# A change to a kernel

A Trainium2 kernel in raw Bass. Each change is traced through the code before it is run; then its result is given, and at the end why.

## The inputs

From the reference program:

~~~python
D_MODEL = 2048
BATCH = 1
SEQ = 256
DEPTH = 2
EXPAND = 2
D_INNER = EXPAND * D_MODEL
PLE_DIM = 256
N_MIXERS = 2
POOL_WINDOWS = (2, 4, 8, 16)
N_POOL_GROUPS = len(POOL_WINDOWS)
POOL_GROUP_DIM = D_INNER // N_POOL_GROUPS
LRU_HEADS = 16
LRU_BLOCK = D_INNER // LRU_HEADS
CONV_WIDTH = 4
LRU_C = 8.0
RMS_EPS = 1e-6
N_POOL_LAYERS = (DEPTH + 1) // 2
N_LRU_LAYERS = DEPTH // 2
MLA_HEADS = 8
MLA_NOPE = 128
MLA_ROPE = 64
MLA_QK = MLA_NOPE + MLA_ROPE
MLA_V = 128
MLA_Q_RANK = 512
MLA_KV_RANK = 512
MLA_WIDTH = MLA_HEADS * MLA_V
ROPE_THETA = 10000.0
Q_BLOCK = 128
SGU_GROUPS = 8
SGU_CHUNK = 128
SGU_WIDTH = 1024
SGU_GROUP_DIM = SGU_WIDTH // SGU_GROUPS
GLA_HEADS = 4
GLA_DK = 128
GLA_DV = 256
GLA_GATE_RANK = 16
GLA_TAU = 16.0
GLA_CHUNK = 128
GLA_WIDTH = GLA_HEADS * GLA_DV
N_BRANCH = 3
BRANCH_WIDTH = 1024
EPS = 1e-6
IN_COLS = sum(IN_SIZES)
IN_SPLITS = tuple(int(c) for c in np.cumsum(IN_SIZES)[:-1])
_drawn_inputs = setup_inputs
def setup_inputs(seed=0):
    out = dict(first_inputs(seed))
    for name, value in second_inputs(seed + 1).items():
        if name != "x":
            out[name + "_2"] = value
    return out
def setup_inputs(seed=0):
    import zlib
    import numpy as np
    out = dict(_drawn_inputs(seed))
    spreads = {}
    factors = {'conv_b': 3.203,
     'lru_ba': 8.0,
     'lru_bx': 8.0,
     'g_ple_in': 3.72,
     'norm_g_2': 8.0,
     'mla_cq_norm_2': 8.0,
     'mla_ckv_norm_2': 8.0,
     'mla_w_uq_2': 3.654,
     'mla_q_norm_2': 8.0,
     'mla_k_norm_2': 8.0,
     'sgu_v_norm_2': 8.0,
     'sgu_b_s_2': 8.0,
     'gla_w_a2_2': 5.455,
     'gla_b_a_2': 8.0,
     'gla_o_norm_2': 8.0}
    for name, (base, spread) in spreads.items():
        noise = np.random.default_rng([zlib.crc32(name.encode()), seed]).standard_normal(out[name].shape)
        drawn = base * np.exp(spread * noise) if base else spread * noise
        out[name] = __import__('jax').numpy.asarray(drawn.astype(out[name].dtype))
    for name, factor in factors.items():
        out[name] = (out[name] * factor).astype(out[name].dtype)
    return out
~~~

## The kernel

This version passes the check below. Parts that the changes do not touch are left out, as marked.

~~~python
from contextlib import ExitStack
import numpy as np
import concourse.bass as bass
from concourse import mybir
P = 128
HALF = P // 2
T = 256
D = 2048
DI = 4096
ND = D // P
NI = DI // P
PLE = 256
# ... lines 13 to 18 left out
FED = ("window", "gate", "conv", "gqk")
BY_TOKEN = ("gv", "uv", "vb")
CHUNKS = ((0, 1), (1, 2), (2, 4), (4, 8), (8, 12), (12, 16))
SETTLED = {(0, "window", 2): "enter", (0, "pooled", 1): "enter", (0, "silu", 0): "enter", (0, "squared", 1): "enter",
           (0, "gate", 2): "ple", (1, "conv", 2): "enter", (1, "squared", 1): "enter", (1, "gate", 2): "ple",
# ... lines 24 to 43 left out
F32 = mybir.dt.float32
# ... lines 45 to 81 left out
        self.sem, self.steps = sem, 0
    def link(self, eng, ins):
        ins.then_inc(self.sem, 1)
        self.steps += 1
        eng.wait_ge(self.sem, self.steps)
# ... lines 87 to 95 left out
def wait(eng, sem, value):
    if value > 0:
        eng.wait_ge(sem, value)
CHANNELS = (
    [(f"g_pre{l}", ND) for l in range(2)] + [(f"g_post{l}", ND) for l in range(2)]
    + [(f"g_ple_in{l}", ND) for l in range(2)] + [(f"g_ple_out{l}", ND) for l in range(2)]
    + [("pool_b", NI), ("pool_scale", NI)] + [(f"conv_w{k}", NI) for k in range(TAPS)]
    + [("conv_b", NI), ("lru_ba", NI), ("lru_bx", NI), ("lru_L", NI)]
# ... lines 104 to 109 stand in the diff
    COLUMN[_name] = _at
# ... lines 111 to 117 stand in the diff
    _at += _n
N_TABLES = _at
def build(nc, weights, x_in, p_in, channels, inv_counts, tables, positions, w_a2, w_s, b_s, x_scratch,
          out):
    with ExitStack() as ctx:
        def sb(name, shape, dt=F32, into=ctx):
            return into.enter_context(nc.sbuf_tensor(name, shape, dt))
        def sem(name):
            return ctx.enter_context(nc.semaphore(name))
# ... lines 127 to 137 left out
        rstd_r = sb("rstd_r", [P, T])
        rms = sb("rms", [P, T])
        mean_d = sb("mean_d", [P, P])
        power = sb("power", [P, 6])
        ones_col, eps_col, eps4_col, eps128_col = (power[:, 2:3], power[:, 3:4], power[:, 1:2],
# ... lines 143 to 201 left out
        ms_bank = ctx.enter_context(nc.psum_tensor("ms_bank", [P, 2 * T], F32))
# ... lines 203 to 213 left out
        x_updated, x_hi, x_sq, xs_ready = sem("x_updated"), sem("x_hi"), sem("x_sq"), sem("xs_ready")
        ms_ready, root_ready, rstd_ready = (sem("ms_ready"),
                                                      sem("root_ready"), sem("rstd_ready"))
# ... lines 217 to 229 left out
            sem("gla_out"), sem("gla_sq"), sem("gla_normed"))
        att_qsq, att_rsq, att_qms, att_root, att_diag, att_spread, att_krstd, att_read, att_rep, att_roped = (
            sem("att_qsq"), sem("att_rsq"), sem("att_qms"), sem("att_root"), sem("att_diag"),
            sem("att_spread"), sem("att_krstd"), sem("att_read"),
# ... lines 234 to 239 stand in the diff
            sem("att_probs"), sem("att_turned"), sem("att_pt"), sem("att_o"), sem("att_done"))
        sgu_sum, sgu_var, sgu_rstd, sgu_w, sgu_mix, sgu_read, sgu_in, sgu_scaled = (
            sem("sgu_sum"), sem("sgu_var"), sem("sgu_rstd"), sem("sgu_w"), sem("sgu_mix"),
            sem("sgu_read"), sem("sgu_in"), sem("sgu_scaled"))
        act_chain = Chain(sem("act_chain"))
        dve_chain, pool_chain = Chain(sem("dve_chain")), Chain(sem("pool_chain"))
        def col(name, m, n=1):
            c = COLUMN[name]
            return chan[:, c + m:c + m + n]
# ... lines 249 to 259 left out
        for layer in range(2):
# ... lines 261 to 276 left out
            stage("gate", [Product(ND, from_xs) for _ in range(4)], ND // 4, "t q p")
# ... lines 278 to 319 left out
        norms = {}
        for l in range(2):
            for which in ("enter", "out", "ple", "gate"):
                norms[l, which] = len(norms)
        for l in (2, 3):
            for which in ["enter", "cq", "ckv"] + [f"gla{h}" for h in range(G_HEADS)]:
                norms[l, which] = len(norms)
# ... lines 327 to 353 left out
        READ = {"D": dve_read, "A": act_read}
# ... lines 355 to 399 left out
        def _(sp):
            def load(n, slot):
                if n >= n_units:
                    return
                wait(sp, lo_done, n - SLOTS + 1)
# ... lines 405 to 427 left out
        def _(pe):
# ... lines 429 to 464 left out
            def settle(norm_of, slot, tile, moving):
                pe.wait_ge(root_ready, norms[norm_of] + 1)
# ... lines 467 to 494 left out
            def mean_square(l, which, source):
                wait(pe, root_ready, norms[l, which])
# ... lines 497 to 499 left out
                ins.then_inc(ms_ready, 1)
            def first_unit(s, operand, ready, tile_of):
                w_of = [slice(c * P, (c + 1) * P) for c in range(UNIT_TILES)]
                bank_of = [product_bank(s, j // 4, j % 4) for k, j in tile_of]
                pe.wait_ge(x_hi, 1)
# ... lines 505 to 521 left out
            def first_turn(s, operand, ready, after_unit):
# ... lines 523 to 527 left out
                for u in range(s.units * width // 4):
# ... lines 529 to 536 left out
                    if led:
                        pe.wait_ge(x_hi, 2 * s.layer * ND + 1)
                        for half in (slice(0, T), slice(T, 2 * T)):
                            for c, (k, j) in enumerate(tile_of):
                                bank, w = product_bank(s, j // 4, j % 4), slice(c * P, (c + 1) * P)
                                nc.tensor.matmul(bank, w_hi[:, slot, w], operand[:, k, half],
                                                 start=(j < 4 and half.start == 0), stop=False,
                                                 skip_group_check=True)
                            if half.start == 0:
                                ready(0)
                    for c, (k, j) in enumerate([] if led else tile_of):
# ... lines 548 to 552 left out
                        nc.tensor.matmul(bank, w_hi[:, slot, w], operand[:, k, T:2 * T], start=False, stop=False,
                                         skip_group_check=True)
# ... lines 555 to 569 left out
            def keep_warm(count):
                for _ in range(count):
                    nc.tensor.matmul(pm[:, 0, 0:P], mean_d[:, :], mean_d[:, :], start=True, stop=True)
            def token_column(source):
                for tb in range(2):
                    ins = nc.tensor.matmul(ms_bank[:, T + tb:T + tb + 1], source[:, tb * P:(tb + 1) * P],
                                           tab[:, TABLE["ident"]][:, 0:1], start=(tb == 0), stop=(tb == 1),
                                           skip_group_check=True)
# ... lines 578 to 585 left out
            def gla_scored(c, n):
# ... lines 587 to 599 left out
                if half:
                    nc.tensor.matmul(pm[:, 1, 3 * P:4 * P], g_d[n % 2][:, 3, 0:P], g_q[:, 3, P:2 * P],
                                     start=True, stop=True)
                    wait(pe, gla_normed, c * G_HEADS + h)
# ... lines 604 to 621 left out
            def gla(c):
# ... lines 623 to 626 left out
                wait(pe, att_done, c * A_HEADS)
                pe.wait_ge(rstd_ready, norms[c + 2, "enter"] + 1)
# ... lines 629 to 636 left out
            def gla_results(c):
                for h in range(G_HEADS):
# ... lines 639 to 645 left out
                    if h == 0:
                        yield 23
                        pe.wait_ge(rstd_ready, norms[c + 2, "ckv"] + 1)
                        pe.wait_ge(root_ready, norms[c + 2, "gla0"] + 1)
# ... lines 650 to 687 left out
            def attention_spread(c, r):
# ... lines 689 to 692 left out
                for h in range(4):
                    row = 32 * h + 2 + r
                    for part in range(2):
                        ins = nc.tensor.matmul(pm[:, h // 2, (h % 2) * T:(h % 2 + 1) * T],
                                               ident_r[:, row:row + 1].broadcast_to([P, P]), rows_r[:, part, :],
                                               start=(part == 0), stop=(part == 1))
                ins.then_inc(att_spread, 1)
            def attention_scores(c, h):
# ... lines 701 to 707 left out
                for tb in range(2):
                    keys = slice(0, (tb + 1) * P)
                    o_ = pm[:, 0, 0:P] if tb == 0 else pm[:, 0, P:3 * P]
                    tok = slice(tb * P, (tb + 1) * P)
# ... lines 712 to 714 left out
            def attention_turn(c, h):
                g = c * A_HEADS + h
                pe.wait_ge(att_probs, g + 1)
                wait(pe, att_pt, g)
                for t in range(3):
                    ins = nc.tensor.transpose(pm[:, 1, t * P:(t + 1) * P],
                                              probs[h % 2][:, t * P:(t + 1) * P],
                                              tab[:, TABLE["ident"]])
                ins.then_inc(att_turned, 1)
            def attention_output(c, h):
                g = c * A_HEADS + h
                pe.wait_ge(att_pt, g + 1)
                wait(pe, att_done, g)
                v0, v1 = (a_v[:, b, h * P:(h + 1) * P] for b in range(2))
                nc.tensor.matmul(pm[:, 2, 0:T], v0, probs_t[:, 0:T], start=True, stop=False, skip_group_check=True)
                nc.tensor.matmul(pm[:, 2, P:T], v1, probs_t[:, T:T + P], start=False, stop=True,
                                 skip_group_check=True).then_inc(att_o, 1)
            def attention(c):
# ... lines 733 to 742 left out
                nc.tensor.matmul(pm[:, 0, T:2 * T], tab[:, TABLE["rep2"]], ka, start=True, stop=True)\
# ... lines 744 to 757 left out
            keep_warm(12)
            pe.wait_ge(consts_ready, 1)
            feeds = 0
            for n, s in enumerate(stages):
                l = s.layer
                ready = after = None
                if s.fed:
                    if l == 3:
                        pe.wait_ge(att_done, A_HEADS)
                    fed_turn(s, feeds, "ple" if s.name == "gate" else "enter")
                    feeds += 1
# ... lines 769 to 800 left out
                if s.name == "gate":
                    pe.wait_ge(*read_of(s, 3, 0))
                    keep_warm(4)
                    pe.wait_ge(root_ready, norms[l, "gate"])
                    for j, (a, made, at) in enumerate(((acc[:, :], pool_done, s.end["p"]),
# ... lines 806 to 814 stand in the diff
        @block.scalar
        def _(sc):
            def split_hi(n, slot, free):
                if n >= n_units:
                    return
                sc.wait_ge(raw_in[slot], (n - slot) * 4 + 16)
                wait(sc, pe_mark, free)
                nc.scalar.activation(w_hi[:, slot, :], raw[:, slot, :], ACT.Copy).then_inc(hi_done, 1)
            def hi_tiles(f, gain, chunk):
# ... lines 824 to 830 left out
                for k in range(k0, k1):
                    nc.scalar.activation(xs[:, k, 0:T], x_buf[:, k, :], ACT.Copy, scale=col(gain, k))\
                        .then_inc(x_hi, 1)
# ... lines 834 to 844 left out
            def fed_turn(s, f, gain):
# ... lines 846 to 848 left out
                if f == 0:
                    hi_tiles(f, gain, 0)
                    for first_, (ready_, made) in enumerate(((raw_half, half_hi), (raw_in[0], hi_done))):
                        w = slice(first_ * UNIT // 2, (first_ + 1) * UNIT // 2)
                        sc.wait_ge(ready_, 16)
                        nc.scalar.activation(w_hi[:, 0, w], raw[:, 0, w], ACT.Copy).then_inc(made, 1)
# ... lines 855 to 879 left out
                elif f < 5:
                    if s.name != "gate":
# ... lines 882 to 886 left out
                    if s.name == "gate":
# ... lines 888 to 908 left out
                for u in range(8, 2 * s.units):
# ... lines 910 to 912 left out
                    if u == (15 if f in LATE_SUMS else 14):
                        root(s.layer, "ple" if s.name == "gate" else "enter")
            def root(l, which, width=D, eps=eps_col):
                q = norms[l, which]
                sc.wait_ge(ms_ready, q + 1)
# ... lines 918 to 923 stand in the diff
                    .then_inc(scaled, 1)
            def rope_tables():
                sc.wait_ge(rope_arg, 1)
                nc.scalar.activation(rope_sin[:], sq[:], ACT.Sin).then_inc(rope_done, 1)
                nc.scalar.activation(rope_cos[:], acc_kv[:], ACT.Sin).then_inc(rope_done, 1)
            def latent_norms(c):
                yield 17
                root(c + 2, "cq", RANK)
                yield 19
                root(c + 2, "ckv", RANK)
# ... lines 934 to 938 left out
            def gla(c):
# ... lines 940 to 945 left out
                nc.scalar.activation(g_e, g_e, ACT.Ln, bias=ones_col).then_inc(gla_exp, 1)
# ... lines 947 to 953 left out
            def gla_results(c):
                for h in range(G_HEADS):
# ... lines 956 to 960 left out
                    root(c + 2, f"gla{h}", 2 * P, eps128_col)
            def spatial_gate(c):
# ... lines 963 to 971 left out
                for tb in range(2):
                    yield 53 + tb
                    if tb == 0:
                        sc.wait_ge(sgu_rstd, c + 1)
                    ins = nc.scalar.activation(s_v[tb], s_v[tb], ACT.Copy, scale=s_rstd[:, tb:tb + 1])
                ins.then_inc(sgu_scaled, 1)
            def attention(c):
                for r in range(4):
# ... lines 980 to 982 left out
                    wait(sc, att_qms, 4 * c + r)
# ... lines 984 to 987 left out
                nc.scalar.activation(root_rows, pm[:, 2, 0:T], ACT.Sqrt, scale=1.0 / QK, bias=eps_col)\
# ... lines 989 to 996 left out
                for r in range(2):
                    yield 75 + 2 * r
                    sc.wait_ge(att_spread, 2 * c + r + 1)
                    for b in range(2):
                        at = 4 * r + 2 * b
                        nc.scalar.activation(k_rstd[:, at:at + 2, :].rearrange("p a b -> p (a b)"),
                                             pm[:, b, :], ACT.Copy).then_inc(att_krstd, 1)
                for h in range(A_HEADS + 2):
                    g = c * A_HEADS + h
                    if h >= 2:
                        yield 80 + 3 * h
                        sc.wait_ge(att_o, g - 1)
                        nc.scalar.activation(q_buf[:, h - 2, :], pm[:, 2, 0:T], ACT.Copy).then_inc(att_done, 1)
                    yield 81 + 3 * h if h else 80
                    if 1 <= h <= A_HEADS:
                        sc.wait_ge(att_turned, g)
                        nc.scalar.activation(probs_t[:], pm[:, 1, 0:3 * P], ACT.Copy).then_inc(att_pt, 1)
                    if h < A_HEADS:
                        sc.wait_ge(att_max, g + 1)
                        for tb in range(2):
                            span = slice(0, P) if tb == 0 else slice(P, 3 * P)
                            nc.scalar.activation(probs[h % 2][:, span], att_s[h % 2][:, span], ACT.Exp,
                                                 scale=q_scale_of(tb, h),
                                                 bias=s_bias[:, h % 2, tb:tb + 1],
                                                 accum_out=s_sum[:, h % 2, tb:tb + 1])\
# ... lines 1022 to 1026 left out
            nc.scalar.activation(power[:, 5:6], mean_d[:, 0:1], ACT.Copy)
            sc.wait_ge(gain_in, 16)
            feeds = gelus = 0
            side = None
            for n, s in enumerate(stages):
# ... lines 1032 to 1038 stand in the diff
                             f"norm_g{l - 2}")
                    feeds += 1
                if s.name == "conv":
                    sc.dma_start(x_scratch, x_buf).then_inc(x_saved, 16)
                if s.name == "pooled":
                    nc.scalar.activation(tiny[:, 1, :], col("lru_L", 0, NI), ACT.Abs).then_inc(decay_e, 1)
# ... lines 1045 to 1055 left out
                def head(i, h):
                    m = i * 8 + 2 * h
                    t = i * 4 + h
                    for j in range(4):
                        sc.wait_ge(pe_mark, product_end(s, i, 6 * h + j))
                        if j == 0:
                            wait(sc, lru_y, t - 1)
                        nc.scalar.activation(lru_act[h % 2][:, j, :], product_bank(s, i, 6 * h + j), ACT.Tanh, scale=0.5,
                                             bias=half_b[:, j // 2, m + j % 2:m + j % 2 + 1])\
# ... lines 1065 to 1072 left out
                def head_root(i, h):
# ... lines 1074 to 1076 left out
                    nc.scalar.activation(m_, m_, ACT.Sqrt, scale=1.0 / 16).then_inc(lru_root, 1)
                def turn(i):
                    for u in range(s.units):
# ... lines 1080 to 1095 left out
                        for i_, j in events(s, i, u):
                            m = i_ * s.width + j
                            if s.name == "plain":
# ... lines 1099 to 1101 left out
                                nc.scalar.activation(gated[:, m, :], product_bank(s, i_, j), ACT.Copy)\
                                    .then_inc(act_read, 1)
                                if j == 13:
                                    hi_tiles(feeds, f"g_ple_in{l}", 1)
                                    split_hi(n_, n_ % SLOTS, used_before(s, i, u))
                                continue
                            if s.name == "squared":
                                sc.wait_ge(pe_mark, product_end(s, i_, j))
                                wait(sc, pool_done, m + (s.base["p"] - 3))
                                nc.scalar.activation(o_buf[:, m, :], product_bank(s, i_, j), ACT.Copy,
                                                     scale=col(f"g_post{l}", m))
# ... lines 1113 to 1117 left out
                            if s.name == "latent":
                                sc.wait_ge(*read_of(s, i_, j))
                                nc.scalar.activation(latent[:, m, 0:T], val[:, j % 4, :], ACT.Copy,
                                                     scale=col(("cq_g%d" if m < 4 else "ckv_g%d")
# ... lines 1122 to 1129 left out
                            if s.name == "gate" and m:
                                gate_tanh(m - 1)
                            if s.name == "gate" and m >= 2:
                                scale_gated(l, m - 2)
                            if s.name == "gate" and m == 4:
                                sc.wait_ge(scaled, l * ND + 1)
                                for a, source in ((0, x_buf), (1, o_buf)):
                                    nc.scalar.activation(lead[:, a, :], source[:, 0, :], ACT.Copy,
                                                         scale=col("norm_g0" if l else "g_pre1", 0)).then_inc(lead_ready, 1)
                            if s.name in ("silu", "za", "zc", "zb"):
                                sc.wait_ge(*read_of(s, i_, j))
                                wait(sc, pool_done, m + (s.base["p"] - 3))
# ... lines 1142 to 1150 left out
                        if s.name == "squared" and i == 1 and u == 3:
                            sc.wait_ge(p_loaded, 16 * (l + 1))
                            sc.wait_ge(pe_mark, s.mark0)
                            nc.scalar.activation(xs[:, ND - NP_:ND, 0:T], p_raw[:], ACT.Copy).then_inc(p_hi, 1)
                        if s.name == "plain" and u == 1:
                            root(l, "out")
                        if s.name == "plain" and u == 2:
                            hi_tiles(feeds, f"g_ple_in{l}", 0)
                        if s.name == "plain" and u == 3:
                            hi_tiles(feeds, f"g_ple_in{l}", 2)
# ... lines 1161 to 1173 left out
                def tanh_z(i, h, j):
                    z = i * 8 + 2 * h + j
                    sc.wait_ge(*read_of(named[1, "lru"], i, 6 * h + 4 + j))
                    wait(sc, pool_done, z + (named[1, "lru"].base["p"] - 1))
# ... lines 1178 to 1183 left out
                def last_tap(m):
# ... lines 1185 to 1187 left out
                    nc.scalar.activation(wide[:, m, :], taps_in[:, m % 2, PAD:], ACT.Identity,
                                         scale=col(f"conv_w{TAPS - 1}", m), bias=col("conv_b", m))\
# ... lines 1190 to 1198 left out
                if s.name == "gate":
                    gate_tanh(ND - 1)
                    nc.scalar.activation(power[:, 5:6], eps_col, ACT.Sqrt)
# ... lines 1202 to 1209 left out
        def _(ve):
# ... lines 1211 to 1218 left out
                ve.wait_ge(pe_mark, product_end(s, i, j))
                return product_bank(s, i, j)
            def norm(l, which, dest):
                q = norms[l, which]
# ... lines 1223 to 1228 stand in the diff
                if f in (2, 4):
                    ve.wait_ge(scaled, (f // 2 - 1) * ND + k1)
                link(nc.vector.tensor_tensor(o_, o_, rstd_r[:, None, :].broadcast_to([P, k1 - k0, T]), ALU.mult))
                nc.vector.tensor_tensor(x_buf[:, k0:k1, :], x_buf[:, k0:k1, :], o_, ALU.add)\
                    .then_inc(x_updated, 1)
# ... lines 1234 to 1240 stand in the diff
                nc.vector.tensor_tensor(xs[:, 0, T:2 * T], x_, hi.bitcast(F32), ALU.subtract).then_inc(xs_ready, 1)
            def lows(f, gain, chunk):
                for k in range(*CHUNKS[chunk]):
                    ve.wait_ge(x_hi, f * ND + k + 1)
                    nc.vector.scalar_tensor_tensor(
                        out=xs[:, k, T:2 * T], in0=x_buf[:, k, :], scalar=col(gain, k),
                        in1=xs[:, k, 0:T].bitcast(F32), op0=ALU.mult, op1=ALU.subtract)\
                        .then_inc(xs_ready, 1)
            def fed_turn(s, f, gain):
# ... lines 1250 to 1267 left out
                elif f == 5:
                    lows(f, gain, 5)
                    for u in range(7):
                        split(u)
# ... lines 1272 to 1277 stand in the diff
                        update(f, 2)
                        lows(f, gain, 2)
                    if s.name == "gate":
                        update(f, 3)
# ... lines 1282 to 1301 left out
                for u in range(7, 2 * s.units):
                    split(u)
                    if u == (15 if f in LATE_SUMS else 14):
                        norm(s.layer, "ple" if s.name == "gate" else "enter", rstd_x)
# ... lines 1306 to 1310 left out
            def rope_angles():
# ... lines 1312 to 1315 left out
                link(nc.vector.tensor_scalar(ang, n_, tab[:, TABLE["inv_freq"]], None, ALU.mult))
                magic = 1.5 * 2.0 ** 23
                link(nc.vector.tensor_scalar(n_, ang, 1.0 / (2 * np.pi), magic, ALU.mult, ALU.add))
# ... lines 1319 to 1322 left out
                pi = float(np.nextafter(np.float32(np.pi), np.float32(0)))
# ... lines 1324 to 1326 left out
                nc.vector.tensor_scalar(n_, n_, -1.0, float(np.pi / 2), ALU.mult, ALU.add)\
                    .then_inc(rope_arg, 1)
            def latent_norms(c):
                yield 18
                norm(c + 2, "cq", rstd_r)
                yield 20
                norm(c + 2, "ckv", rstd_kv)
            def gla_difference(c, n, levels):
                h, half = divmod(n, 2)
                b_ = b_cum[:, h, :]
                for t in levels:
# ... lines 1338 to 1340 left out
                    ins = nc.vector.tensor_tensor(
                        g_d[n % 2][:, t, :].rearrange("p (n s) -> p n s", s=span), by_span,
                        mid.broadcast_to([P, T // span, span]), ALU.subtract)
                return ins
            def gla_select(c, n):
                h, half = divmod(n, 2)
                ve.wait_ge(gla_scores, c * 2 * G_HEADS + n + 1)
                if not half:
                    wait(ve, gla_out, c * G_HEADS + h)
                bits = lambda a: a.bitcast(mybir.dt.uint32)
                for t in range(3 if half else 4):
# ... lines 1352 to 1355 left out
                    ins = nc.vector.copy_predicated(
                        g_a[:, 0:3:2, :].rearrange("p c (n b m) -> p c n b m", b=2, m=m)[:, :, :, 1, :],
                        bits(mask)[:, :, :, None].broadcast_to([P, 2, HALF // m, m]),
# ... lines 1359 to 1361 left out
                if half:
                    nc.vector.tensor_copy(g_a[:, 1, :], pm[:, 1, 3 * P:4 * P])
                    both = slice(TABLE["ident"].start, TABLE["mirror"].stop)
# ... lines 1365 to 1368 left out
            def gla(c):
                yield -15
                ve.wait_ge(tok_ready, 2 * c + 1)
                nc.vector.tensor_copy(tok_rstd[:, 0:2], ms_bank[:, T:T + 2]).then_inc(tok_read, 1)
                ve.wait_ge(gla_logit, c + 1)
                for h in range(G_HEADS):
                    ins = nc.vector.tensor_scalar(g_x[:, h, :], pm[:, h // 2, (h % 2) * T:(h % 2 + 1) * T],
                                                  col(f"b_a{c}", h), None, ALU.add)
# ... lines 1377 to 1407 left out
            def gla_results(c):
                for h in range(G_HEADS):
# ... lines 1410 to 1419 left out
                    if h == 0:
                        yield 24
                        ve.wait_ge(tok_ready, 2 * c + 2)
                        nc.vector.tensor_copy(tok_rstd[:, 2:4], ms_bank[:, T:T + 2]).then_inc(tok_read, 1)
# ... lines 1424 to 1448 left out
            def softmax_start(c, h):
# ... lines 1450 to 1463 left out
                for tb in range(2):
                    ins = nc.vector.scalar_tensor_tensor(
                        out=s_bias[:, slot, tb:tb + 1], in0=s_max[:, slot, tb:tb + 1], scalar=-1.0,
                        in1=q_scale_of(tb, h), op0=ALU.mult, op1=ALU.mult)
                ins.then_inc(att_max, 1)
            def softmax_end(c, h):
                g, p_, slot = c * A_HEADS + h, probs[h % 2], h % 2
                ve.wait_ge(att_exp, 2 * g + 2)
                link(nc.vector.reciprocal(s_inv[:, slot, :], s_sum[:, slot, :]))
# ... lines 1473 to 1475 left out
            def attention(c):
# ... lines 1477 to 1487 left out
                nc.vector.tensor_scalar(q_buf[:, 0:8, :], q_buf[:, 0:8, :], col(f"gq_nope{c}", 0),
                                        col(f"gk_nope{c}", 0), ALU.mult, ALU.mult)
                yield 65
                nc.vector.tensor_scalar(x1, x1, col(f"gq_r1{c}", 0), None, ALU.mult)
                link(nc.vector.tensor_scalar(x2, x2, col(f"gq_r2{c}", 0), None, ALU.mult))
                cos2, sin2 = (t[:, None, :].broadcast_to([P, 2, T]) for t in (rope_cos[:], rope_sin[:]))
# ... lines 1494 to 1499 left out
                nc.vector.reciprocal(rstd_rows, root_rows).then_inc(att_rrows, 1)
                ve.wait_ge(att_rrows, c + 1)
                yield 68
                nc.vector.tensor_copy(ident_r, tab[:, TABLE["ident"]])
# ... lines 1504 to 1510 left out
                nc.vector.tensor_scalar(kr[:, 0, :], pm[:, 0, 0:T], col(f"gk_r1{c}", 0), None, ALU.mult)
                link(nc.vector.tensor_scalar(kr[:, 1, :], pm[:, 0, T:2 * T], col(f"gk_r2{c}", 0), None,
# ... lines 1513 to 1524 left out
            nc.vector.memset(mean_d[:], 1.0 / D).then_inc(mean_made, 1)
# ... lines 1526 to 1534 left out
            def lru_decay():
                nc.vector.tensor_scalar(half_b[:, 0, :], col("lru_ba", 0, NI), 0.5, None, ALU.mult)
                nc.vector.tensor_scalar(half_b[:, 1, :], col("lru_bx", 0, NI), 0.5, None, ALU.mult)
                ve.wait_ge(decay_e, 2)
                e, s2, s_, t_ = (tiny[:, j, :] for j in range(4))
                link(nc.vector.tensor_scalar(t_, e, 2.0, None, ALU.add))
                link(nc.vector.reciprocal(t_, t_))
                link(nc.vector.tensor_tensor(s_, e, t_, ALU.mult))
                yield
                link(nc.vector.tensor_tensor(s2, s_, s_, ALU.mult))
                link(nc.vector.tensor_scalar(t_, s2, 1.0 / 15, None, ALU.mult))
                for c in (13, 11, 9, 7, 5, 3):
                    link(nc.vector.scalar_tensor_tensor(out=t_, in0=t_, scalar=1.0 / c, in1=s2,
# ... lines 1548 to 1551 left out
                link(nc.vector.scalar_tensor_tensor(out=t_, in0=t_, scalar=1.0, in1=s_,
                                                    op0=ALU.add, op1=ALU.mult))
                link(nc.vector.tensor_scalar(s_, col("lru_L", 0, NI), -LRU_C / 2, 0.0, ALU.mult, ALU.max))
                link(nc.vector.scalar_tensor_tensor(out=decay[:], in0=t_, scalar=LRU_C, in1=s_,
# ... lines 1556 to 1565 left out
            feeds = gelus = 0
            side = None
            half_done = []
            decay_steps = lru_decay()
            for n, s in enumerate(stages):
                l = s.layer
                if n and s.name not in ("pooled", "lru", "squared", "uq", "uk", "uv"):
# ... lines 1573 to 1579 stand in the diff
                if s.name == "gv":
                    side = Side(latent_norms(l - 2), gla_results(l - 2), gla(l - 2), spatial_gate(l - 2),
                                attention(l - 2))
                def first(i, j):
                    m = i * s.width + j
# ... lines 1585 to 1590 left out
                    elif s.name == "window":
                        wait(ve, pool_done, m + (s.base["p"] - 3))
                        nc.vector.tensor_tensor(win[:, j % 4, PAD:], product(s, i, j), rstd_x[:],
                                                ALU.mult).then_inc(dve_read, 1)
                    elif s.name == "pooled":
                        nc.vector.tensor_scalar(wide[:, m, :], product(s, i, j), col("pool_b", m),
                                                col("pool_scale", m), ALU.add, ALU.mult)\
                            .then_inc(dve_read, 1)
                    elif s.name in ("silu", "gate", "za", "zc", "zb", "ub", "latent"):
                        if s.name in ("latent", "ub"):
                            wait(ve, pool_done if s.name == "latent" else inner_ready,
# ... lines 1602 to 1620 left out
                    elif s.name in ("rope_k", "gqk", "uq", "uk"):
# ... lines 1622 to 1624 left out
                        r_ = {"uq": rstd_r, "uk": rstd_kv}.get(s.name, rstd_x)
                        nc.vector.tensor_tensor(dest, source, r_[:], ALU.mult).then_inc(dve_read, 1)
                    elif s.name == "mix":
# ... lines 1628 to 1636 left out
                        if branch == 0:
                            wait(ve, pool_done, m + (s.base["p"] - 1))
# ... lines 1639 to 1654 left out
                def second(i, j):
# ... lines 1656 to 1659 left out
                    elif s.name == "conv":
                        x_, o_ = taps_in[:, j % 2, :], wide[:, m, :]
                        ve.wait_ge(act_ready, m + (s.base["t"] + 1))
                        for tap in range(TAPS - 1):
                            at = PAD - (TAPS - 1) + tap
                            ins = nc.vector.scalar_tensor_tensor(
                                out=o_, in0=x_[:, at:at + T], scalar=col(f"conv_w{tap}", m), in1=o_,
# ... lines 1667 to 1670 left out
                    elif s.name == "latent":
                        ve.wait_ge(act_ready, m + (s.base["t"] + 1))
                        nc.vector.scalar_tensor_tensor(
                            out=latent[:, m, T:2 * T], in0=v,
                            scalar=col(("cq_g%d" if m < 4 else "ckv_g%d") % (l - 2), m % 4),
# ... lines 1676 to 1859 left out
        def _(gp):
# ... lines 1861 to 1901 left out
            def sum_squares(f):
                wait(gp, xs_ready, (f + 1) * ND if f in LATE_SUMS else 0)
                wait(gp, x_updated, f * len(CHUNKS))
# ... lines 1905 to 1918 left out
            feeds = 0
            for n, s in enumerate(stages):
# ... lines 1921 to 1931 left out
                if s.name in ("squared", "gate", "latent"):
                    before_ = {"squared": "out", "gate": "gate", "latent": "cq"}
                    wait(gp, ms_ready, norms[l, before_[s.name]])
                    link(nc.gpsimd.memset(acc[:], 0.0))
                def post(i, j, group=None):
# ... lines 1937 to 1939 left out
                    wait(gp, pool_done, m + s.base["p"])
                    if s.name == "window":
                        x_ = win[:, j % 4, :]
                        gp.wait_ge(*read_of(s, i, j))
                        wait(gp, tile_split, m - 3)
# ... lines 1945 to 2004 left out
                def split_z(t):
                    for j in range(2):
                        z = 2 * t + j
                        wait(gp, pool_done, z + named[1, "lru"].base["p"])
                        gp.wait_ge(res_ready, z + (named[1, "lru"].base["q"] + 1))
                        split(inner[:, z, :], act[:, j, :])
                def gelu_inner(m):
# ... lines 2012 to 2015 left out
                    wait(gp, res_ready, m + (s.base["q"] - (1 if s.by_token else 3)))
# ... lines 2017 to 2046 left out
def feature_major(a):
    t, f = a.shape
    return a.reshape(t, f // P, P).transpose(2, 1, 0)
def tiles(w):
    k, n = w.shape
    return w.reshape(k // P, P, n // P, P).transpose(2, 0, 1, 3)
def stream(parts):
    flat = np.concatenate([p.reshape(-1, P, P) for p in parts])
    return np.ascontiguousarray(flat.reshape(-1, UNIT_TILES, P, P).transpose(0, 2, 1, 3)
                                .reshape(-1, P, UNIT))
def constant_tables():
    i = np.arange(P)
    t = {"ident": np.eye(P), "mirror": np.eye(P)[::-1]}
# ... lines 2060 to 2065 left out
    t["masks"] = np.concatenate(masks, 1)
    t["tri"] = i[:, None] <= i[None]
    t["neg"] = np.where(i[:, None] >= i[None], 0.0, NEG)
    t["rep1"] = (i[:, None] < 32) & (i[:, None] == i[None] % 32)
    t["rep2"] = (i[:, None] >= 32) & (i[:, None] < 64) & (i[:, None] - 32 == i[None] % 32)
    t["pick"] = np.arange(35)[None] == 3
    t["q_rows"] = np.arange(P + 1)[None] == 32 * (i[:, None] // 32) + 1
    t["k_rows"] = (i[:, None] < ROPE) & (i[None] % 32 // 2 == 1)
    t["by_head"] = i[:, None] == 32 * (np.arange(16) % 4) + np.arange(16) // 4
    t["mirrored"] = (P - 1 - i).astype(np.uint32).view(np.float32)[:, None]
    t["unused"] = np.zeros((P, 1))
    exps = np.arange(0, ROPE, 2, dtype=np.float32) / np.float32(ROPE)
    t["inv_freq"] = np.tile(np.float32(1.0) / np.float32(10000.0) ** exps, 4)[:, None]
    return np.ascontiguousarray(
        np.concatenate([np.broadcast_to(t[k], (P, n)) for k, n in TABLES], 1).astype(np.float32))
def kernel(**inputs):
    import concourse.bacc as bacc
    from concourse.bass_utils import run_bass_kernel_spmd
    a = {k: np.asarray(v) for k, v in inputs.items()}
# ... lines 2085 to 2087 left out
    def by_token(w):
        return w.reshape(-1, 4, *w.shape[1:]).transpose(0, 2, 1, 3, 4)
# ... lines 2090 to 2102 left out
    starts = np.cumsum((0,) + sizes)
    names = ("cq", "ckv", "kr", "za", "ub", "vb", "zb", "gq", "gk", "gv", "ar", "zc", "gate")
    part = {n: slice(starts[i], starts[i + 1]) for i, n in enumerate(names)}
    for l in range(2):
        w = a["w_in_2"][l]
        kr_ar = np.concatenate([w[:, part["kr"]], w[:, part["ar"]], np.zeros((D, 48), np.float32)], 1)
        parts += first_by_rows(tiles(np.concatenate([w[:, part["gq"]], w[:, part["gk"]]], 1)))
        parts += [tiles(kr_ar), by_token(tiles(w[:, part["gv"]]))] + [tiles(w[:, part[n]]) for n in ("cq", "ckv")]
        parts.append(by_token(tiles(w[:, part["vb"]])))
        w_q = a["mla_w_uq_2"][l].reshape(RANK, A_HEADS, QK)
        half = ROPE // 2
        parts.append(tiles(np.concatenate(
            [w_q[:, :, :NOPE].reshape(RANK, -1)]
            + [w_q[:, g:g + 4, at:at + half].reshape(RANK, -1)
               for g in (0, 4) for at in (NOPE, NOPE + half)], 1)))
        w_kv = a["mla_w_ukv_2"][l].reshape(RANK, A_HEADS, 2 * P)
        parts += [tiles(w_kv[:, :, :P].reshape(RANK, -1)), by_token(tiles(w_kv[:, :, P:].reshape(RANK, -1)))]
        parts += [tiles(w[:, part[n]]) for n in ("zc", "ub", "zb", "za")]
        gates = tiles(w[:, part["gate"]]).reshape(3, ND, ND, P, P)
# ... lines 2122 to 2127 left out
    def columns(v):
        return v.reshape(-1, P).T
# ... lines 2130 to 2137 left out
    for l in range(2):
        named[f"norm_g{l}"] = a["norm_g_2"][l]
        named[f"cq_g{l}"], named[f"ckv_g{l}"] = a["mla_cq_norm_2"][l], a["mla_ckv_norm_2"][l]
        named[f"v_g{l}"], named[f"o_g{l}"] = a["sgu_v_norm_2"][l], a["gla_o_norm_2"][l]
        named[f"b_a{l}"] = a["gla_b_a_2"][l]
        for k, g in (("q", a["mla_q_norm_2"][l]), ("k", a["mla_k_norm_2"][l])):
            named[f"g{k}_nope{l}"] = g[:NOPE]
            named[f"g{k}_r1{l}"] = np.tile(g[NOPE:NOPE + ROPE // 2], 4)
# ... lines 2146 to 2151 stand in the diff
        "weights": weights,
        "x_in": np.ascontiguousarray(feature_major(a["x"][0])),
        "p_in": np.ascontiguousarray(np.stack([feature_major(a["p"][l, 0]) for l in range(2)])),
        "channels": channels,
        "tables": constant_tables(),
        "positions": np.ascontiguousarray(np.broadcast_to(a["positions_2"][0], (P, T))),
        "w_a2": w_a2,
        "w_s": np.ascontiguousarray(a["sgu_w_s_2"].transpose(0, 3, 1, 2)),
        "b_s": np.ascontiguousarray(np.broadcast_to(a["sgu_b_s_2"][:, None], (2, P, S_GROUPS, P))),
        "inv_counts": np.ascontiguousarray(
            np.broadcast_to(counts.astype(np.float32)[None], (P, 4, PAD))),
# ... lines 2163 to 2166 left out
    aps = [nc.dram_tensor(k, arrays[k].shape, mybir.dt.from_np(arrays[k].dtype),
# ... lines 2168 to 2173 left out
    return np.ascontiguousarray(got.transpose(2, 1, 0)).reshape(1, T, D)
~~~

## The check

Each version is built for the chip and then run in the instruction-level simulator with its race detector on. The run must end, and the outputs must be finite and agree with the reference within bounds. A version can fail by a data race, a semaphore race, a deadlock, NaN or inf, wrong values, a read of memory that it has not written, or a refusal by the build. The simulator fills memory that was never written with NaN and refuses most reads of bytes that still belong to an earlier tile.

## Change 1, to the kernel above

~~~diff
--- before.py
+++ after.py
@@ -104,6 +104,7 @@
     + [(f"{k}{l}", n) for l in range(2) for k, n in (
         ("norm_g", ND), ("cq_g", 4), ("ckv_g", 4), ("v_g", 8), ("o_g", 2), ("b_a", 4),
         ("gq_nope", 1), ("gk_nope", 1), ("gq_r1", 1), ("gq_r2", 1), ("gk_r1", 1), ("gk_r2", 1))]
+    + [("ident", P)]
 )
 COLUMN, _at = {}, 0
 for _name, _n in CHANNELS:
@@ -111,7 +112,7 @@
     _at += _n
 N_CHANNELS = _at
 TABLES = [("ident", P), ("mirror", P), ("masks", 2 * (P - 1)), ("tri", P), ("neg", P), ("rep1", P),
-          ("rep2", P), ("inv_freq", 1), ("pick", 35), ("q_rows", P + 1), ("k_rows", P), ("by_head", 16), ("mirrored", 1), ("unused", 156)]
+          ("rep2", P), ("inv_freq", 1), ("pick", 35), ("q_rows", P + 1), ("k_rows", P), ("by_head", 16), ("mirrored", 1), ("unused", 28)]
 TABLE, _at = {}, 0
 for _name, _n in TABLES:
     TABLE[_name] = slice(_at, _at + _n)
@@ -234,6 +235,7 @@
             sem("att_rep"), sem("att_roped"))
         lru_gated = sem("lru_gated")
         att_columns, att_rrows, att_scaled = sem("att_columns"), sem("att_rrows"), sem("att_scaled")
+        row_spread, row_copied = sem("row_spread"), sem("row_copied")
         lead_ready, gla_folded, v_saved, v_mirrored = sem("lead_ready"), sem("gla_folded"), sem("v_saved"), sem("v_mirrored")
         q_turned, q_cleared, q_moved, att_scores, att_max, att_exp, att_probs, att_turned, att_pt, att_o, att_done = (
             sem("q_turned"), sem("q_cleared"), sem("q_moved"), sem("att_scores"), sem("att_max"), sem("att_exp"),
@@ -806,9 +808,19 @@
                                                        (val[:, 1, :], sq_ahead, l + 1),
                                                        (val[:, 0, :], sq_last, l + 1))):
                         pe.wait_ge(made, at)
-                        ins = nc.tensor.matmul(ms_bank[:, 0:T], mean_d[:, :], a, start=(j == 0), stop=(j == 2))
+                        for tb in range(2):
+                            ins = nc.tensor.matmul(ms_bank[:, T + tb:T + tb + 1], a[:, tb * P:(tb + 1) * P],
+                                                   mean_d[:, 0:1], start=(j == 0 and tb == 0),
+                                                   stop=(j == 2 and tb == 1), skip_group_check=True)
                     ins.then_inc(ms_ready, 1)
-                    keep_warm(15)
+                    keep_warm(7)
+                    pe.wait_ge(rstd_ready, norms[l, "gate"] + 1)
+                    for tb in range(2):
+                        ins = nc.tensor.matmul(ms_bank[:, tb * P:(tb + 1) * P],
+                                               rms[:, 4 + tb:5 + tb].broadcast_to([P, P]), col("ident", 0, P),
+                                               start=True, stop=True, skip_group_check=True)
+                    ins.then_inc(row_spread, 1)
+                    keep_warm(9)
                 if s.name == "mix":
                     assert side.finished()
                     side = None
@@ -918,6 +930,13 @@
                 wait(sc, rstd_ready, q)
                 nc.scalar.activation(rms[:], ms_bank[:, 0:T], ACT.Sqrt, scale=D / width,
                                      bias=eps).then_inc(root_ready, 1)
+            def gate_root(l):
+                q = norms[l, "gate"]
+                sc.wait_ge(ms_ready, q + 1)
+                wait(sc, rstd_ready, q)
+                nc.scalar.activation(rms[:, 0:2], ms_bank[:, T:T + 2], ACT.Sqrt, bias=eps4_col).then_inc(root_ready, 1)
+                sc.wait_ge(row_spread, l + 1)
+                nc.scalar.activation(rstd_r[:], ms_bank[:, 0:T], ACT.Copy).then_inc(row_copied, 1)
             def scale_gated(l, m):
                 sc.wait_ge(res_ready, m + (named[l, "gate"].base["q"] + 1))
                 nc.scalar.activation(o_buf[:, m, :], gated[:, m, :], ACT.Copy, scale=col(f"g_ple_out{l}", m))\
@@ -1032,7 +1051,7 @@
                 l = s.layer
                 if s.fed:
                     if s.name != "gate" and 0 < feeds < 5:
-                        root(feeds // 2 - 1, "gate", eps=eps4_col)
+                        gate_root(feeds // 2 - 1)
                         for m in (ND - 2, ND - 1):
                             scale_gated(feeds // 2 - 1, m)
                     fed_turn(s, feeds, f"g_pre{l}" if l < 2 and s.name != "gate" else f"g_ple_in{l}" if l < 2 else
@@ -1223,6 +1242,9 @@
                 ve.wait_ge(root_ready, q + 1)
                 nc.vector.reciprocal(dest[:, 0:T], rms[:]).then_inc(rstd_ready, 1)
                 ve.wait_ge(rstd_ready, q + 1)
+            def gate_norm(l):
+                ve.wait_ge(root_ready, norms[l, "gate"] + 1)
+                nc.vector.reciprocal(rms[:, 4:6], rms[:, 0:2]).then_inc(rstd_ready, 1)
             def update(f, chunk):
                 k0, k1 = CHUNKS[chunk]
                 o_ = o_buf[:, k0:k1, :]
@@ -1234,7 +1256,8 @@
             def lead_tile(f):
                 x_, t_, hi = lead[:, 0, :], lead[:, 1, :], xs[:, 0, 0:T]
                 ve.wait_ge(lead_ready, f)
-                link(nc.vector.tensor_tensor(t_, t_, rstd_r[:], ALU.mult))
+                ve.wait_ge(row_spread, f // 2)
+                link(nc.vector.tensor_tensor(t_, t_, ms_bank[:, 0:T], ALU.mult))
                 nc.vector.tensor_tensor(hi, x_, t_, ALU.add).then_inc(x_hi, 1)
                 link(nc.vector.tensor_tensor(x_, x_, t_, ALU.add))
                 ve.wait_ge(x_hi, f * ND + 1)
@@ -1272,6 +1295,7 @@
                 else:
                     if s.name != "gate":
                         lead_tile(f)
+                        ve.wait_ge(row_copied, f // 2)
                         update(f, 1)
                         update(f, 0)
                         lows(f, gain, 1)
@@ -1573,7 +1597,7 @@
                     wait(ve, pool_done, s.base["p"])
                 if s.fed:
                     if s.name != "gate" and 0 < feeds < 5:
-                        norm(feeds // 2 - 1, "gate", rstd_r)
+                        gate_norm(feeds // 2 - 1)
                     fed_turn(s, feeds, f"g_pre{l}" if l < 2 and s.name != "gate" else f"g_ple_in{l}" if l < 2 else
                              f"norm_g{l - 2}")
                     feeds += 1
@@ -2146,6 +2170,7 @@
             named[f"g{k}_r2{l}"] = np.tile(g[NOPE + ROPE // 2:], 4)
     w_a2 = np.zeros((2, P, 512), np.float32)
     w_a2[:, ROPE:ROPE + 16] = a["gla_w_a2_2"]
+    named["ident"] = np.eye(P, dtype=np.float32).reshape(-1)
     channels = np.ascontiguousarray(np.concatenate([columns(named[k]) for k, _ in CHANNELS], 1))
     counts = np.stack([w / np.minimum(np.arange(1, PAD + 1), w) for w in POOL_WINDOWS])
     arrays = {
~~~

### Trace

1. The hunks in order.
- `CHANNELS` gains `("ident", P)`: 128 more columns in `chan`.
- `TABLES`: `unused` shrinks from 156 to 28 columns.
- New semaphores `row_spread`, `row_copied`.
- PE, stage "gate": the mean square goes to columns `T + tb` of `ms_bank`; after a wait on `rstd_ready`, two matmuls write `ms_bank[:, tb*P:(tb+1)*P]` from `rms[:, 4+tb]` and increment `row_spread`.
- ScalarE: new `gate_root`, Sqrt into `rms[:, 0:2]`, then a copy of `ms_bank[:, 0:T]` into `rstd_r`, incrementing `row_copied`.
- ScalarE: `gate_root` replaces `root(.., "gate")`.
- VectorE: new `gate_norm`, reciprocal `rms[:, 0:2]` to `rms[:, 4:6]`.
- `lead_tile` waits on `row_spread` and reads `ms_bank[:, 0:T]` instead of `rstd_r`.
- `fed_turn` waits on `row_copied` after `lead_tile`.
- VectorE: `gate_norm` replaces `norm(.., "gate", rstd_r)`.
- Host: `named["ident"]` is a flat identity.

2. Tables and space. `columns(v)` gives `eye.reshape(-1, P).T`, a 128 by 128 identity, so `col("ident", 0, P)` is correct. `chan` grows by 512 bytes a partition and `tab` shrinks by 128 columns, 512 bytes; the net is zero. `unused` is last in `TABLES` and its `[P, 1]` zeros broadcast to 28 columns, so no other slice moves. The `chan_in` wait that would order PE after the load of the `ident` columns of `chan` is not printed for PE, but `rstd_ready` follows ScalarE's Sqrt through `root_ready`, and that Sqrt follows `sc.wait_ge(chan_in, 16)`.

3. Geometry. `ms_bank` is `[P, 2 * T]` fp32, 512 columns, 2048 bytes a partition: exactly one PSUM bank. Columns 0:256 and 256:258 therefore share the bank on all four quadrants.

4. Sums. For j = 0, 1, 2 and tb = 0, 1 the stationary operand is `a[:, tb*P:(tb+1)*P]`, 128 by 128, and the moving operand `mean_d[:, 0:1]` holds 1/D. The output is `[128, 1]`: token tb*128+p on partition p. Could the two groups spoil each other? Only (j=0, tb=0) has `start`. It clears the bits of the whole bank and writes column 256. (0, 1) finds column 257 clear and overwrites. j = 1, 2 add. The Trainium skill, page "PSUM — Partial Sum Buffer", gives this as a working idiom when the columns are disjoint, and 256 and 257 are. The increment of `ms_ready` sits on the last matmul, and matmuls complete in program order.

5. Counts. `norms[0,"gate"]` is 3 and `norms[1,"gate"]` is 7. `gate_root(0)` runs at feeds 2 (`2 // 2 - 1 = 0`) and waits `ms_ready >= 4`, `rstd_ready >= 3`, then raises `root_ready` to 4. `gate_norm(0)` waits for 4 and raises `rstd_ready` to 4. PE waits `rstd_ready >= 4`. At feeds 4: l = 1, values 8, 7, 8, 8. Each old counter still gets one increment per norm. The old scale was `D / width = 1`, and the new Sqrt passes none; the bias is `eps4_col` in both.

6. Can the new PE wait hang? PE stalls at the end of stage "gate" on `rstd_ready`. ScalarE reaches `gate_root` at the head of the next fed stage, before its `fed_turn`, and VectorE reaches `gate_norm` likewise, after `wait(ve, pool_done, s.base["p"])`. PE has already waited on `pool_done` at `s.end["p"]`. The printed chain is `ms_ready`, `root_ready`, `rstd_ready`, `row_spread`, with no backward edge. The tails of the gate stage on these engines are partly left out.

7. Spread matmuls. The stationary operand has `rms[k, 4+tb]` in every column m, and the moving one is the identity, so `out[m, n] = rms[n, 4+tb]`, the factor of token tb*128+n on every partition. That is the layout `rstd_r` had. Both have `start=True`; the second clears bits, not data, and nothing accumulates. Do these writes collide with the Sqrt's read of columns 256:258? The Sqrt completes before `root_ready`, which precedes `rstd_ready`, which PE awaits. Whether the builder takes a step-0 fp32 stationary operand the Trainium skill does not say; this stays open.

8. `rms`. ScalarE writes 0:2 after `rstd_ready >= q`, so the previous reciprocal has finished its read. VectorE writes 4:6 after `root_ready`. PE reads 4:6 after `rstd_ready`. The next `root` overwrites all of `rms` on ScalarE, later than `sc.wait_ge(row_spread, l + 1)`, so PE's read is complete by then.

9. The two readers of the bank. ScalarE: `sc.wait_ge(row_spread, l + 1)`, then `activation(rstd_r[:], ms_bank[:, 0:T], ACT.Copy)`. VectorE: `ve.wait_ge(row_spread, f // 2)`, then `tensor_tensor(t_, t_, ms_bank[:, 0:T], ALU.mult)`. For f = 2, l = 0 both wait for the value 1; for f = 4, l = 1 both wait for 2. One increment by PE releases both. One PSUM input on the VectorE instruction is legal.

10. Does any line order these two reads? `lead_ready` is raised by ScalarE during stage "gate" at m == 4, before `gate_root`, so it says nothing about the copy. `ve.wait_ge(row_copied, f // 2)` stands after `lead_tile(f)`, so it orders `update` behind the copy, not the multiply. In the other direction, ScalarE has no wait between `row_spread` and its copy; `dve_chain` is awaited by VectorE alone. The start of VectorE's `fed_turn` is left out, but those lines are unchanged and cannot name `row_copied`; a wait there on a later ScalarE result is not shown. By the printed lines, ScalarE and VectorE read the same 256 columns of one bank on all 128 partitions, started by the same event.

11. Are two reads harmless? The same PSUM page states that any two of the engines on one bank and quadrant at once raise a collision error, a ScalarE read against a VectorE read included, and that colliding readers mostly get wrong data. Before the change only ScalarE read this bank here and VectorE read SBUF `rstd_r`. The change creates an unordered pair, first at feed 2, again at feed 4.

12. `rstd_r`. Its writer moves from VectorE to ScalarE. Earlier readers are VectorE's `update` calls of the gate feed; they precede `gate_norm` on the VectorE queue, and each multiply is closed by `link`, so they finish before `rstd_ready`, hence before `row_spread`. Later readers sit behind `row_copied`. The wait dropped with `norm`, `ve.wait_ge(rstd_ready, q + 1)`, guarded a read of `rstd_r` that `row_copied` now guards.

13. Later PE writes to `ms_bank`. `mean_square` for "enter", one of them, waits `root_ready >= 4`, already met before the two reads. Its remaining waits are left out; `sum_squares` depends on `x_updated` or `xs_ready`, which VectorE raises after `lead_tile` and, for `x_updated`, after `row_copied`. This path looks ordered, though it cannot be confirmed in full.

14. Weighing. Arithmetic, accumulation flags, counts and space hold. The open builder question in step 7 would come first in time but has no printed rule against it. The fault that follows from the printed lines is the unordered ScalarE and VectorE access to the single bank of `ms_bank`, present on every schedule at feed 2. The forecast is a PSUM bank conflict reported as a data race; a pass would need the detector to ignore read pairs or an unseen wait.

Verdict before the run: it fails with a data race (chance of passing: 24 in 100).

### Result

The version failed with a data race.

~~~text
PsumBankConflict: PSUM bank conflict (core 0): Activation READ(ms_bank) and the earlier DVE READ(ms_bank) both use PSUM bank 4, partitions 0-31, and nothing orders them: the earlier instruction is DVE instruction #633 and engine Activation is only synchronized with DVE instructions through #632.
Prior Instruction I-39393 : DVE TensorTensor wait:S[row_spread]>=1 out=[dt.float32@lru_a_set+256:[[512, 128], [1, 256]]] in=[dt.float32@lru_a_set+256:[[512, 128], [1, 256]], dt.float32@ms_bank_set:[[512, 128], [1, 256]]] op=AluOpType.mult  update:S[dve_chain]++1
Current Instruction I-34019 : ACT Activation wait:S[row_spread]>=1 out=[dt.float32@rstd_r_set:[[256, 128], [1, 256]]] in=[dt.float32@ms_bank_set:[[512, 128], [1, 256]], 0, 1, 0] func=ActivationFunctionType.Copy  update:S[row_copied]++1
~~~

## Trying a fix

Step 10 found it: DVE #633 is the `lead_tile` multiply, I-34019 the `rstd_r` copy, both released by `row_spread` 1 on bank 4. `gate_root` must wait for the first `x_hi` of the coming feed, which keeps the multiply first; both feeds use that line.

~~~diff
--- before.py
+++ after.py
@@ -937,4 +937,5 @@
                 nc.scalar.activation(rms[:, 0:2], ms_bank[:, T:T + 2], ACT.Sqrt, bias=eps4_col).then_inc(root_ready, 1)
                 sc.wait_ge(row_spread, l + 1)
+                sc.wait_ge(x_hi, 2 * (l + 1) * ND + 1)
                 nc.scalar.activation(rstd_r[:], ms_bank[:, 0:T], ACT.Copy).then_inc(row_copied, 1)
             def scale_gated(l, m):
~~~

The add that raises `x_hi` follows the multiply's `link`, so the copy starts after the bank read. The counts are 33 and 65; later increments by ScalarE follow its own wait. `lead_tile` names no later ScalarE result, so no cycle is printed, but the head of VectorE's `fed_turn` is left out. A hidden fault behind the first, such as a later write to `ms_bank`, is the larger risk; a pass is likelier than not. Chance of passing: 84 in 100.

The patched version passed the check.

The pass confirms that the pair is ordered at both feeds and that no second fault showed in the simulator; the patched version was not run on a chip. The patch cures the fault. It gives up the overlap of copy and multiply, and the copy also waits for the add that raises `x_hi`. Waiting on `row_copied` before the multiply, in place of the new wait, would also order them, copy first (not run). The forecast's doubt about left-out lines did not materialise.

## Why change 1 failed

The deciding rule comes from the Trainium skill, page "PSUM — Partial Sum Buffer": two engines may not be on one bank and quadrant at once, read against read included. By that page, two such reads that overlap in time on a chip raise a collision error, and the readers mostly get wrong data (not run on a chip). Before the change the multiply read SBUF `rstd_r`, so it did not touch the bank.

The trace in hindsight. Steps 9 to 11 decided it, and they hold. The doubt of step 7 is settled for the build: the step-0 fp32 stationary operand was accepted. Step 10's doubt is settled too: no left-out wait orders the pair. Steps 6, 10 and 13 rested on left-out lines, and step 5 assumed a default scale of 1; the patched version keeps those lines, so the simulator accepts them, which settles nothing about the chip. The repeat at feed 4 follows from the code; the failing run stopped earlier, so feed 4 was not reached without the patch. The trace named no second fault, and the patched version showed none.

To carry over. When a change lets two engines access the same quadrant of one PSUM bank, check for a wait that puts one access after the other's completion; a shared wait on the producer does not order the two, and even two reads collide there if they overlap in time.
